# A change to a kernel

A Trainium2 kernel in raw Bass. Each change is traced through the code before it is run; then its result is given, and at the end why.

## The inputs

From the reference program:

~~~python
D_MODEL = 1024
BATCH = 1
SEQ = 1024
DEPTH = 2
DEC_BATCH = 8
DEC_SEQ = 8
PAST_LEN = 2048
PAGE_SIZE = 128
N_A = DEPTH // 2
N_B = DEPTH - N_A
D_RNN = D_MODEL
N_LRU_BLOCKS = 4
LRU_BW = D_RNN // N_LRU_BLOCKS
CONV_W = 4
C_GATE = 8.0
N_HEADS = 16
N_KV_HEADS = 4
HEAD_DIM = 64
GROUP = N_HEADS // N_KV_HEADS
WINDOW = 128
ATTN_BLOCK = WINDOW
N_BUCKETS = 32
MAX_DISTANCE = 128
D_FF = 3 * D_MODEL
FFN_CONV_W = 3
EPS = 1e-6
NEG_INF = -1e30
kernel_name = "yoco_rglru_swa_sink_convffn_step"
~~~

The reference program's inputs, by name, type and shape:

~~~text
x_prompt: float32 [1, 1024, 1024]
x_sample: float32 [8, 8, 1024]
state_lru_h: float32 [1, 8, 1024]
state_lru_conv: float32 [1, 8, 3, 1024]
state_ffn_conv: float32 [2, 8, 2, 3072]
cache_k_win: float32 [8, 128, 4, 64]
cache_v_win: float32 [8, 128, 4, 64]
a_norm: float32 [1, 1024]
a_w_in: float32 [1, 1024, 2048]
a_conv_w: float32 [1, 4, 1024]
a_conv_b: float32 [1, 1024]
a_gate_r_w: float32 [1, 4, 256, 256]
a_gate_r_b: float32 [1, 1024]
a_gate_i_w: float32 [1, 4, 256, 256]
a_gate_i_b: float32 [1, 1024]
a_lambda: float32 [1, 1024]
a_w_out: float32 [1, 1024, 1024]
kv_norm: float32 [1024]
w_kv: float32 [1024, 512]
b_kv: float32 [512]
k_norm: float32 [64]
b_norm: float32 [1, 1024]
w_q: float32 [1, 1024, 1024]
b_q: float32 [1, 1024]
q_norm: float32 [1, 64]
sinks: float32 [1, 16]
w_o: float32 [1, 1024, 1024]
b_o: float32 [1, 1024]
rel_bias: float32 [32, 16]
f_norm: float32 [2, 1024]
f_w_up: float32 [2, 1024, 6144]
f_conv_w: float32 [2, 3, 3072]
f_conv_b: float32 [2, 3072]
f_w_down: float32 [2, 3072, 1024]
~~~

## The kernel

This version passes the check below. Parts that the changes do not touch are left out, as marked.

~~~python
from contextlib import ExitStack
import numpy as np
import concourse.bass as bass
from concourse import mybir
P = 128
F32 = mybir.dt.float32
F32R = mybir.dt.float32r
ACT = mybir.ActivationFunctionType
ALU = mybir.AluOpType
AX_X = mybir.AxisListType.X
ds = bass.ds
D = 1024
SEQ = 1024
DEC_B = 8
DEC_T = 8
NS = DEC_B * DEC_T
T = SEQ + NS
KD = D // P
LRU_BLOCKS = 4
CONV_W = 4
D_FF = 3 * D
FT = D_FF // P
FFN_W = 3
HEADS = 16
KV_HEADS = 4
HD = 64
WIN = 128
# ... lines 28 to 34 left out
CHUNKS = [(0, 384), (384, 384), (768, 320)]
FB = 6
NFB = FT // FB
# ... lines 38 to 41 left out
N_KV = N_F0 + NFB * (FB + KD // 2)
N_Q = N_KV + 2
# ... lines 44 to 46 left out
(C_ANORM, C_CONVW, C_CONVB, C_RB, C_IB, C_LAM, C_KVN, C_BN, C_FN, C_BO, C_BQ, C_BKV, C_SCONV, C_SH) = \
    (0, 1, 5, 6, 7, 8, 9, 10, 11, 13, 14, 15, 16, 40)
NPROW = 48
# ... lines 50 to 52 left out
TB = (T + P - 1) // P
# ... lines 54 to 60 left out
class Tally:
    def __init__(self, eng, sem):
        self.eng, self.sem, self.at = eng, sem, 0
    def mark(self, ins):
        ins.then_inc(self.sem, 1)
        self.at = self.at + 1
    def settle(self):
        self.eng.wait_ge(self.sem, self.at)
def wait(eng, sem, value):
    if not isinstance(value, int) or value > 0:
        eng.wait_ge(sem, value)
def build(nc, A):
    with ExitStack() as ctx:
        def sem(name):
            return ctx.enter_context(nc.semaphore(name))
        base = (nc.sbuf_base + 63) // 64 * 64
        top = [base]
        def at(name, shape, dt, offset):
            return nc.alloc_sbuf_tensor_at(name, shape, dt, offset=offset)
        def take(name, shape, dt):
            offset = top[0]
            top[0] += (int(np.prod(shape[1:])) * 4 + 31) // 32 * 32
            return at(name, shape, dt, offset)
# ... lines 84 to 89 left out
        reg_b = top[0]
# ... lines 91 to 95 left out
        convin = take("convin", [P, 1120], F32)
        y = take("y", [P, T], F32)
        rstd = take("rstd", [P, T], F32)
        t1 = take("t1", [P, T], F32)
        t2 = take("t2", [P, T], F32)
        pcol = take("pcol", [P, KD, NPROW + 4], F32)
# ... lines 102 to 104 left out
        ident = take("ident", [P, P], F32)
        ones = take("ones", [P, P], F32)
        blockones = take("blockones", [P, P], F32)
        epst = take("epst", [P, 1], F32)
        hst = take("hst", [P, 2, 2 * TB], F32)
        qkn = take("qkn", [P, 2], F32)
# ... lines 111 to 116 stand in the diff
        assert top[0] <= nc.sbuf_usable_end, top[0]
        def split_of(big):
            return ([big[:, k, :] for k in range(FB)] + [sc4[:, k, :] for k in range(2)],
                    [big[:, FB + k, :] for k in range(FB)] + [sc4[:, 2 + k, :] for k in range(2)])
        split_a, split_b = split_of(sa), split_of(sb)
        z = at("z", [P, KD, T], F32, reg_b)
        xchi = at("xchi", [P, 2, T], F32R, reg_b + KD * T * 4)
        xclo = at("xclo", [P, 2, T], F32R, reg_b + (KD + 2) * T * 4)
        xcf = at("xcf", [P, 4, T], F32, reg_b + KD * T * 4)
# ... lines 126 to 131 stand in the diff
        vt = at("vt", [P, NB, 256], F32, reg_v)
        bias = at("bias", [P, HEADS, 2 * WIN], F32, reg_x)
        ck = at("ck", [P, DEC_B, 256], F32, reg_x + HEADS * 2 * WIN * 4)
        vp = at("vp", [P, NB - 1, 256], F32, reg_x + HEADS * 2 * WIN * 4)
        kct = at("kct", [P, 2, DEC_B * WIN], F32, reg_x + HEADS * 2 * WIN * 4 + DEC_B * 256 * 4)
# ... lines 137 to 155 left out
        ps = ctx.enter_context(nc.psum_tensor("ps", [P, 8, 512], F32))
        raw_ready = [sem(f"raw_ready{s}") for s in range(2)]
        hi_ready = [sem(f"hi_ready{s}") for s in range(2)]
        lo_ready = [sem(f"lo_ready{s}") for s in range(2)]
        bank_ready = [sem(f"bank_ready{b}") for b in range(6)]
        bank_free = [sem(f"bank_free{b}") for b in range(6)]
        rows_in = [sem(f"rows_in{i}") for i in range(9)]
# ... lines 163 to 169 stand in the diff
        dve_seq = sem("dve_seq")
        pool_seq = sem("pool_seq")
        sq_done = sem("sq_done")
        sq_added = sem("sq_added")
        stat_ready = sem("stat_ready")
        stat_sqrt = sem("stat_sqrt")
        xn_mult = sem("xn_mult")
        xn_hi = sem("xn_hi")
        xn_lo = sem("xn_lo")
        xn_lo_pool = sem("xn_lo_pool")
# ... lines 180 to 255 left out
        def chunk(c):
            return ds(CHUNKS[c][0], CHUNKS[c][1])
        def bank(b, c):
            return ps[:, b, 0:CHUNKS[c][1]]
# ... lines 260 to 273 left out
            return ap.rearrange("p (b c) -> p b c", c=KB)
        def requests(ap):
# ... lines 276 to 296 stand in the diff
        Z_LO_PARTS = 2 * Z_DVE
        Z_HI = 3 * (KD - 2) + 2
        Z_LO = Z_LO_PARTS + 2
        def z_split_by(c, k):
            if c < 2 and k < Z_DVE:
                return z_lo, Z_DVE * c + k + 1
# ... lines 303 to 309 stand in the diff
        def root_buffer(i):
            return rstd if i % 2 else convin
# ... lines 312 to 346 left out
        def job_out(job, bank_no):
# ... lines 348 to 354 left out
            _, tt, h = job
# ... lines 356 to 358 left out
        n_set_act, n_set_dve = (NSET + 1) // 2, NSET // 2
        GROUPS = [(0, 2), (2, 1), (3, 2), (5, 1), (6, 2), (8, 1)]
# ... lines 361 to 364 left out
        def end_out(m):
            q, g = ends[m]
            t0, nt = GROUPS[g]
# ... lines 368 to 440 left out
        def _(eng):
            def token_rows(tt):
                if tt < 8:
                    src, dst = A["x_prompt"][0, tt * P:(tt + 1) * P, :], xrows[:, tt, :]
                else:
                    src, dst = A["x_sample"].rearrange("b t d -> (b t) d"), xrows[0:NS, 8, :]
                eng.dma_start(dst, src).then_inc(rows_in[tt], 16)
# ... lines 448 to 467 left out
            def load(n, s, src, cols):
                if not isinstance(n, int):
                    n = eng.snap(eng.to_reg(n))
                    eng.wait_ge(rows_in[0], 16)
                wait(eng, lo_ready[s], n)
# ... lines 473 to 476 left out
            def gate_load(n, s, w, c):
                if not isinstance(n, int):
                    n = eng.snap(eng.to_reg(n))
                    eng.wait_ge(rows_in[0], 16)
                wait(eng, lo_ready[s], n)
# ... lines 482 to 484 left out
            def conv_loads(c):
                for s in range(2):
                    load(4 * c, s, w_cols(w_in, D + c * 256 + s * P), KD * P)
            def lru_loads(c):
                if not isinstance(c, int):
                    conv_loads(c)
                load(4 * c + 1, 0, w_cols(w_in, c * 256), KD * P)
# ... lines 492 to 503 stand in the diff
                for r, src in ((0, A["f_conv_w"][layer]), (3, A["f_conv_b"][layer:layer + 1, :]),
                               (4, A["state_ffn_conv"][layer].rearrange("b w d -> (b w) d"))):
# ... lines 506 to 626 left out
            for q in range(KD // 2):
# ... lines 628 to 635 left out
                for g in range(3):
                    t0, t1_ = 3 * g, min(3 * g + 3, 8)
# ... lines 638 to 653 left out
        def _(pe):
            pe.wait_ge(const_ready, 4)
            def set_up(first, end):
                for m in range(first, end):
                    job, bk = setup[m], SET_BANK[m]
                    before_m = [i for i in range(m) if SET_BANK[i] == bk]
                    if before_m:
                        pe.wait_ge(tr_act if before_m[-1] % 2 == 0 else tr_dve, before_m[-1] // 2 + 1)
                    if job[0] == "p":
                        pe.wait_ge(prm_in, 16 * N_PRM)
                        for i in range(4):
                            k = 4 * job[1] + i
                            last = pe.transpose(ps[:, bk, i * NPROW:(i + 1) * NPROW], prow[:, k * P:(k + 1) * P],
                                                ident[NS:NS + NPROW, NS:NS + NPROW])
                    elif job[0] == "f":
                        pe.wait_ge(frm_in, 16 * N_FRM)
                        for i in range(12):
                            k = 12 * job[1] + i
                            last = pe.transpose(ps[:, bk, i * NFROW:(i + 1) * NFROW], frow[:, k * P:(k + 1) * P],
                                                ident[0:NFROW, 0:NFROW])
                    else:
                        _, tt, h = job
                        w = P if tt < 8 else NS
                        pe.wait_ge(rows_in[tt], 16)
                        for i in range(4):
                            k = 4 * h + i
                            last = pe.transpose(ps[:, bk, i * w:(i + 1) * w], xrows[0:w, tt, k * P:(k + 1) * P],
                                                ident[0:w, 0:w])
                    last.then_inc(tr_ready, 1)
            def piece(n, s, c, nk, m, before=None, k0=0):
                wait(pe, bank_free[3 * s + c], n)
                out = bank(3 * s + c, c)
                mhi, mlo = m
                for k in range(nk):
                    if before:
                        before(c, k)
                    w = ds((k0 + k) * P, P)
                    pe.matmul(out, whi[s][:, w], mhi[k][:, chunk(c)], start=(k == 0), stop=False)
                    pe.matmul(out, whi[s][:, w], mlo[k][:, chunk(c)], start=False, stop=False)
                    last = pe.matmul(out, wlo[s][:, w], mhi[k][:, chunk(c)], start=False, stop=(k == nk - 1))
                last.then_inc(bank_ready[3 * s + c], 1)
            def unit(n, s, nk, m, before=None, stats_of=None):
                pe.wait_ge(hi_ready[s], n + 1)
                pe.wait_ge(lo_ready[s], n + 1)
# ... lines 698 to 702 left out
            def split_done(p, v=None):
                def before(c, k):
                    if (c, k) == (0, 0):
                        pe.wait_ge(xs_lo, xs_tiles(p) + FB)
                    if k == FB:
                        pe.wait_ge(xs_lo, xs_tiles(p) + FB + 2 * (c + 1))
                    if v is not None and k == 2 and c < 2:
# ... lines 710 to 768 stand in the diff
                unit(4 * c + 1, 0, KD, split_a)
                pe.wait_ge(xc_lo, 2 * c + 2)
                for m in range(2):
                    for s in (1, 0):
                        n = 4 * c + 2 - s
                        pe.wait_ge(hi_ready[s], n + 2)
                        pe.wait_ge(lo_ready[s], n + 2)
# ... lines 776 to 781 left out
            for ks in (range(KD - 2), range(KD - 2, KD)):
                for c in range(3):
                    for s in range(2):
                        if ks[0] == 0:
                            if c == 0:
                                pe.wait_ge(hi_ready[s], N_OUT + 1)
                                pe.wait_ge(lo_ready[s], N_OUT + 1)
# ... lines 789 to 817 left out
            def end_job(m):
# ... lines 819 to 828 left out
                t0, nt = GROUPS[g]
# ... lines 830 to 883 left out
            def place_free(u):
# ... lines 885 to 888 left out
                kind, i, c = turns[m - 2]
# ... lines 890 to 918 left out
            def sides(t, c):
                for kind, i, part in side_jobs(t, c):
                    place_free((kind, i, part))
                    if kind == "h":
                        head_stat(i, part)
                    elif kind == "s":
                        spread(i, part)
                    else:
                        prep_job(i)
            def kv_slots(q):
# ... lines 929 to 938 stand in the diff
                        pe.wait_ge(hi_ready[s], N_KV + 2)
                        pe.wait_ge(lo_ready[s], N_KV + 2)
# ... lines 941 to 947 stand in the diff
                                token_stat(i, part)
                    elif q == 1:
                        pe.wait_ge(hroot, 2)
                        state_job(0, 0)
                        state_job(0, 1)
# ... lines 953 to 959 stand in the diff
                pe.wait_ge(lo_ready[s], n + 1)
                for c in range(3):
                    piece(n, s, c, KD, split_b)
                    sides(t, c)
# ... lines 964 to 1118 left out
        def _(act):
            def set_up(first, end):
                for m in range(first, end, 2):
                    act.wait_ge(tr_ready, m + 1)
                    view, dst = job_out(setup[m], SET_BANK[m])
                    act.activation(dst, view, ACT.Copy).then_inc(tr_act, 1)
            def prep(n, s, cols, phase=""):
                act.wait_ge(raw_ready[s], raw_count_at(n, phase))
                wait(act, bank_ready[3 * s + 2], n)
                act.activation(whi[s][:, 0:cols], raw[s][:, 0:cols], ACT.Copy).then_inc(hi_ready[s], 1)
            def prep_gates(n, s):
                act.wait_ge(raw_ready[s], 16 * (n + 2))
                act.wait_ge(bank_ready[3 * s + 2], n)
                act.activation(whi[s][:, 0:4 * P], raw[s][:, 0:4 * P], ACT.Copy).then_inc(hi_ready[s], 2)
# ... lines 1133 to 1185 stand in the diff
                wait(act, stash_done, stashes)
                for c in range(3):
                    act.wait_ge(bank_ready[3 * s + c], n + 1)
                    lo, w = CHUNKS[c]
# ... lines 1190 to 1194 left out
            def lru_block(c, last):
# ... lines 1196 to 1213 left out
                wait(act, hlast_done, 2 * c)
                wait(act, z_ready, 2 * c)
# ... lines 1216 to 1219 left out
                for m in range(2):
                    for s, col in ((1, C_RB), (0, C_IB)):
                        n, kt = 4 * c + 2 - s + m, 2 * c + m
                        t = gate_tiles(c, m)[1 - s]
                        for ch in range(3):
# ... lines 1225 to 1227 left out
                            act.activation(t[:, chunk(ch)], bank(b, ch), ACT.Sigmoid,
                                           bias=pcol[:, ds(kt, 1), col]).then_inc(bank_free[b], 1)
# ... lines 1230 to 1400 left out
            def sides(t, c):
                for kind, i, part in side_jobs(t, c):
                    if kind == "h":
                        head_root(i, part)
                    elif kind == "p":
                        prep_out(i)
            def biased(m, s):
                act.wait_ge(bank_free[3 * s + 2], N_KV + m + 1)
                bias_s = pcol[:, 2 * m + s, C_BKV:C_BKV + 1]
                if m == 0:
                    act.activation(kf[:, s, KS:KT], kf[:, s, KS:KT], ACT.Identity, bias=bias_s).then_inc(kv_biased, 1)
                    keys = blocks(kf[:, s, 0:KS])[:, :, 1:KB]
                    act.activation(keys, keys, ACT.Identity, bias=bias_s).then_inc(kv_biased, 1)
                else:
                    v = (t1, t2)[s]
                    act.activation(v[:, :], v[:, :], ACT.Identity, bias=bias_s).then_inc(kv_biased, 1)
            act.wait_ge(strip_mm, 1)
            act.activation(strip_sb2[:, :], ps[0:HEADS, 7, 0:FV], ACT.Copy).then_inc(strip_cp, 1)
            for s in range(2):
# ... lines 1420 to 1424 left out
                act.activation(sq[:, 0:SEQ].rearrange("p (b q) -> p b q", b=NB), blocks(kf[:, s, 0:KS])[:, :, 1:KB],
                               ACT.Square).then_inc(hsq, 1)
# ... lines 1427 to 1431 left out
            def first_chunk(k):
# ... lines 1433 to 1435 left out
            def second_chunk(k):
# ... lines 1437 to 1439 left out
                elif k == 3:
                    prep(N_Q, 0, KD * P, "q")
# ... lines 1442 to 1453 stand in the diff
            def query_out(t, c):
                n, b = N_Q + t // 2, 3 * (t % 2) + c
                act.wait_ge(bank_ready[b], n + 1)
                act.activation(qz[:, t, chunk(c)], bank(b, c), ACT.Identity, bias=pcol[:, t, C_BQ:C_BQ + 1])\
                   .then_inc(bank_free[b], 1)
            def query_squares(t):
                act.wait_ge(bank_free[3 * (t % 2) + 2], N_Q + t // 2 + 1)
                if t >= 2:
                    act.wait_ge(hnorm, norms_at(t) + 1)
                act.activation(squares_of(2 + t)[:, 0:T], qz[:, t, :], ACT.Square).then_inc(hsq, 1)
# ... lines 1464 to 1509 left out
            def exps(i):
# ... lines 1511 to 1518 left out
                for j, w in enumerate(rows):
                    ins = act.activation(w, w, ACT.Exp, bias=st[:, 0, j:j + 1], scale=-1.0, accum_out=st[:, 1, j:j + 1])
# ... lines 1521 to 1547 left out
        def _(dve):
            seq = Tally(dve, dve_seq)
            dve.memset(ones[:, :], 1.0 / D).then_inc(const_ready, 1)
            dve.memset(epst[:, :], EPS).then_inc(const_ready, 1)
# ... lines 1552 to 1555 left out
            def set_up(first, end):
                for m in range(first + 1, end, 2):
                    dve.wait_ge(tr_ready, m + 1)
                    view, dst = job_out(setup[m], SET_BANK[m])
                    dve.tensor_copy(dst, view).then_inc(tr_dve, 1)
            def prep(n, s, cols):
                dve.wait_ge(hi_ready[s], n + 1)
                dve.tensor_tensor(wlo[s][:, 0:cols], raw[s][:, 0:cols], whi[s][:, 0:cols].bitcast(F32), ALU.subtract)\
                   .then_inc(lo_ready[s], 1)
            def prep_gates(n, s):
                dve.wait_ge(hi_ready[s], n + 2)
# ... lines 1567 to 1648 stand in the diff
            seq.mark(dve.reciprocal(spt[:, 0, :], spt[:, 0, :]))
            seq.settle()
            seq.mark(dve.tensor_tensor(spt[:, 0, :], spt[:, 0, :], spt[:, 1, :], ALU.mult))
            seq.settle()
            seq.mark(dve.tensor_tensor(spt[:, 1, :], spt[:, 0, :], spt[:, 0, :], ALU.mult))
# ... lines 1654 to 1670 left out
            def conv(taps, hist, w, b, hists, free_banks, n, before):
# ... lines 1672 to 1677 left out
                for i in range(taps):
                    t = taps - 1 - i
                    for o, g, m in ((yp, gp[:, t:t + SEQ], "p"), (ys, gs[:, :, t:t + DEC_T], "s")):
                        if i == 0:
                            ins = dve.tensor_scalar(o, g, w(t), b, ALU.mult, ALU.add)
                        else:
                            ins = dve.scalar_tensor_tensor(o, g, w(t), o, ALU.mult, ALU.add)
# ... lines 1685 to 1774 left out
            def added(n, i, s, c, bias_col):
# ... lines 1776 to 1778 left out
                if bias_col is None:
                    ins = dve.tensor_tensor(xt, bank(b, c), xt, ALU.add)
                else:
                    ins = dve.scalar_tensor_tensor(xt, bank(b, c), pcol[:, ds(2 * i + s, 1), bias_col], xt,
                                                   ALU.add, ALU.add)
                ins.then_inc(bank_free[b], 1)
            def residual(n, i, next_cols, bias_col=None, low=None):
                for s in range(2):
# ... lines 1787 to 1789 left out
                    if low:
                        p, gain, big = low
# ... lines 1792 to 1918 left out
            def token_inverse(i):
                dve.wait_ge(hroot, means_at(i) + 1)
                dve.reciprocal(hst[:, i % 2, :], hst[:, i % 2, :]).then_inc(hinv, 1)
            def spread_norm(i, c):
                dve.wait_ge(hspread, spreads_at(i) + c + 1)
                root = spread_out(i, c)
                if i >= 2:
                    q = qz[:, i - 2, chunk(c)]
                    dve.scalar_tensor_tensor(q, q, qkn[:, 0:1], root, ALU.mult, ALU.mult).then_inc(hnorm, 1)
# ... lines 1928 to 1933 left out
                dve.scalar_tensor_tensor(keys, keys, qkn[:, 1:2], root[:, 0:nb * WIN].rearrange("p (b q) -> p b q", b=nb),
                                         ALU.mult, ALU.mult).then_inc(hnorm, 1)
            def head_norm(i):
                root, q = root_buffer(i), qz[:, i - 2, :]
# ... lines 1938 to 1941 left out
                dve.scalar_tensor_tensor(q, q, qkn[:, 0:1], root[:, 0:T], ALU.mult, ALU.mult).then_inc(hnorm, 1)
            dve.tensor_scalar(qkn[:, 0:1], qkn[:, 0:1], SCALE, None, ALU.mult).then_inc(k_gap, 1)
# ... lines 1944 to 1948 left out
            dve.wait_ge(k_gap, 3)
            dve.wait_ge(hmean, 1)
# ... lines 1951 to 1957 stand in the diff
                for c in range(3):
                    spread_norm(i, c)
            dve.wait_ge(x_saved, 16)
            dve.wait_ge(xn_mult, 24 * 2)
            dve.wait_ge(sink_in, 16 * 17)
            dve.tensor_copy(bias[:, :, WIN - 1:WIN], sinkb[:, :].rearrange("p (h o) -> p h o", o=1)).then_inc(bias_sink, 1)
            for t in range(KD - 1):
# ... lines 1965 to 1967 left out
                if t == KD - 3:
                    dve.wait_ge(prep_cp, N_CK)
                    for a in range(2):
                        ins = dve.memset(kct[:, a, :].rearrange("p (r w) -> p r w", w=WIN)[:, :, 0:1], 0.0)
                    ins.then_inc(cache_gap, 1)
            token_inverse(KD)
            def before_exp(i):
# ... lines 1975 to 1999 left out
                for j, (w, sc, bs) in enumerate(parts):
                    ins = dve.tensor_tensor_reduce(w, sc, bs, -1.0, 3.0e38, ALU.add, ALU.min, st[:, 0, j:j + 1])
# ... lines 2002 to 2055 left out
            def low(k):
                dve.wait_ge(z_hi, Z_HI + k + 1)
                dve.tensor_tensor(split_o[1][k], qz[:, k, :], split_o[0][k].bitcast(F32), ALU.subtract).then_inc(z_lo, 1)
# ... lines 2059 to 2081 left out
        def _(pool):
            seq = Tally(pool, pool_seq)
            seq.mark(pool.memset(ident[:, :], 0.0))
            seq.settle()
            pool.affine_select(out=ident[:, :], in_=ident[:, :], compare_op=ALU.not_equal, fill=1.0, base=0,
                               pattern=[[-1, P]], channel_multiplier=1).then_inc(const_ready, 1)
            def add(v, k, c):
# ... lines 2089 to 2100 stand in the diff
            def sum_squares(v):
                for c in range(3):
                    seq.mark(pool.memset(t2[:, chunk(c)], 0.0))
                seq.settle()
                with pool.Fori(0, KD - 1) as k:
                    for c in range(3):
                        add(v, k, c)
                for c in range(3):
# ... lines 2109 to 2124 stand in the diff
                wait(pool, stash_done, stashes)
                pool.tensor_copy(gs[:, :, 0:hist], src.rearrange("p o (b w) -> p (o b) w", b=DEC_B))\
                    .then_inc(hist_ready, 1)
            def new_state(hist, dst_p, dst_s, b, n):
                gp, gs = sp_view(convin, hist)
# ... lines 2130 to 2133 left out
            def lru_block(c, last):
# ... lines 2135 to 2139 left out
                if last:
                    for ch in range(3):
                        for k in range(Z_DVE if ch < 2 else 0, KD - 2):
                            pool.wait_ge(z_hi, (KD - 2) * ch + k + 1)
                            pool.tensor_tensor(split_a[1][k][:, chunk(ch)], z[:, k, chunk(ch)],
                                               split_a[0][k][:, chunk(ch)].bitcast(F32), ALU.subtract).then_inc(z_lo_pool, 1)
                for m in range(2):
# ... lines 2147 to 2149 left out
                    if not last:
# ... lines 2151 to 2154 left out
                        pool.tensor_tensor(zt, zt, h, ALU.mult).then_inc(z_ready, 1)
                    pool.tensor_copy(lstash[:, ds(kt, 1), 35:36], h[:, SEQ - 1:SEQ].rearrange("p (o t) -> p o t", o=1))
                    pool.tensor_copy(lstash[:, ds(kt, 1), 24:32].rearrange("p o b -> p (o b)"),
                                     requests(h[:, SEQ:T])[:, :, DEC_T - 1]).then_inc(hlast_done, 1)
# ... lines 2159 to 2162 left out
            def ffn(layer):
                base = layer * FT
                with pool.Fori(0, FT) as f:
# ... lines 2166 to 2168 left out
                    gp, _ = sp_view(convin, 2)
                    pool.wait_ge(conv_done, 2 * (KD + g) + 2)
                    pool.tensor_copy(fstash[:, ds(f, 1), 0:2], gp[:, SEQ:SEQ + 2].rearrange("p (o w) -> p o w", o=1))
                    pool.tensor_copy(fstash[:, ds(f, 1), 2:18].rearrange("p o (b w) -> p (o b) w", b=DEC_B),
                                     gs[:, :, DEC_T:]).then_inc(stash_done, 1)
# ... lines 2174 to 2183 stand in the diff
                if i == NB // 2:
                    pool.wait_ge(cv_in, 16)
# ... lines 2186 to 2194 left out
                pool.tensor_tensor(w, w, inv.broadcast_to([P, m, w.shape[2]]), ALU.mult).then_inc(p_ready, 1)
# ... lines 2196 to 2224 left out
    arrays, A = {}, {}
# ... lines 2226 to 2228 left out
        A[name] = nc.dram_tensor(f"in_{name}", a.shape, _mybir.dt.from_np(a.dtype), kind="ExternalInput").ap()
    for name, shape in _OUTS:
        A[name] = nc.dram_tensor(f"out_{name}", shape, _mybir.dt.float32, kind="ExternalOutput").ap()
# ... lines 2232 to 2234 left out
~~~

## The check

Each version is built for the chip and then run in the instruction-level simulator with its race detector on. The run must end, and the outputs must be finite and agree with the reference within bounds. A version can fail by a data race, a semaphore race, a deadlock, NaN or inf, wrong values, a read of memory that it has not written, or a refusal by the build. The simulator fills memory that was never written with NaN and refuses most reads of bytes that still belong to an earlier tile.

## Change 1, to the kernel above

~~~diff
--- before.py
+++ after.py
@@ -111,6 +111,7 @@
         sp = take("sp", [P, 2, KD], F32)
         spt = take("spt", [P, 4, KD], F32)
         h0a = take("h0a", [P, 2, DEC_B], F32)
+        an = take("an", [P, KD], F32)
         sinkb = take("sinkb", [P, HEADS], F32)
         sinks_s = take("sinks_s", [P, KV_HEADS], F32)
         stat = take("stat", [P, 3, 4 * NPB], F32)
@@ -126,6 +127,8 @@
         xrows = at("xrows", [P, 9, D], F32, reg_b)
         prow = xrows[NS:NS + NPROW, 8, :]
         frow = at("frow", [NFROW, D_FF], F32, reg_b + 9 * D * 4)
+        anrow = at("anrow", [KD, P], F32, reg_b + 9 * D * 4 + D_FF * 4)
+        assert 9 * D * 4 + D_FF * 4 + P * 4 <= 2 * FB * T * 4
         qz = at("qz", [P, KD, T], F32, reg_a)
         kf = at("kf", [P, 2, KT], F32, reg_a + KD * T * 4)
         reg_v = reg_a + KD * T * 4 + 2 * KT * 4
@@ -163,7 +166,12 @@
         const_ready = sem("const_ready")
         prm_in = sem("prm_in")
         frm_in = sem("frm_in")
-        sq_dve = sem("sq_dve")
+        an_in = sem("an_in")
+        an_tr = sem("an_tr")
+        an_ready = sem("an_ready")
+        in_root = sem("in_root")
+        in_inv = sem("in_inv")
+        in_spread = sem("in_spread")
         tr_ready = sem("tr_ready")
         tr_act = sem("tr_act")
         tr_dve = sem("tr_dve")
@@ -276,21 +284,19 @@
             return ap.rearrange("p (b t) -> p b t", b=DEC_B)
         def w_cols(w, col):
             return w.rearrange("(k p) n -> p k n", p=P)[:, :, ds(col, P)]
-        setup = [("x", tt, half) for tt in range(3) for half in range(2)]
-        setup += [("x", tt, half) for tt in range(3, 6) for half in range(2)]
-        setup += [("p", half) for half in range(2)]
-        setup += [("x", tt, half) for tt in range(6, 9) for half in range(2)]
-        setup += [("f", half) for half in range(2)]
-        SET_BANK = [0, 1, 2, 3, 4, 5] + [0, 1, 2, 3, 4, 5] + [0, 1] + [2, 1, 4, 5, 2, 1] + [6, 7]
-        SET_END = [6, 14, 20]
-        SQ_ACT = [4, 6, 6]
+        setup = [("x", tt, half) for tt in range(9) for half in range(2)]
+        setup += [(kind, half) for kind in "pf" for half in range(2)]
+        SET_BANK = [0, 1, 2, 3, 4, 5] + [1, 2, 4, 5, 1, 2] + [4, 5, 1, 2, 4, 5] + [7, 7, 6, 7]
+        SET_END = [6, 12, 18]
         NSET = len(setup)
+        in_sums = hst[:, 0, 0:9]
+        N_ROWS = 9
         def sq_base(v):
-            return 0 if v == 0 else 24 * v - 24 + sum(SQ_ACT)
+            return N_ROWS + 24 * (v - 1)
+        def roots_base(v):
+            return 3 * (v - 1)
         def lo_base(u):
-            return 0 if u == 0 else 3 * KD + 3 * KD // 2 * (u - 1)
-        def lo_base_pool(u):
-            return 3 * KD // 2 * (u - 1)
+            return 3 * KD // 2 * u
         def xs_tiles(p):
             return 12 * p
         Z_DVE = 3
@@ -303,7 +309,7 @@
             return z_lo_pool, (KD - 2 - Z_DVE) * c + k + 1 - (Z_DVE if c < 2 else 0)
         def norm_buffer(u, i):
             w = CHUNKS[i // KD][1]
-            if u == 0 or i % 4 < 2:
+            if i % 4 < 2:
                 return y[:, ds((i % 2) * 384, w)]
             return convin[:, ds(8 + (i % 2) * 384, w)]
         BY_TOKEN = (0, 1, KD, KD + 1)
@@ -492,12 +498,13 @@
                 gate_load(4 * c + 1, 1, A["a_gate_r_w"], c)
                 gate_load(4 * c + 2, 0, A["a_gate_i_w"], c)
                 load(4 * c + 3, 1, w_cols(w_in, c * 256 + P), KD * P)
-            for tt in range(6):
+            for tt in range(3):
+                token_rows(tt)
+            eng.dma_start(anrow[:, :], A["a_norm"].rearrange("o (k p) -> (o k) p", p=P)).then_inc(an_in, 16)
+            conv_loads(0)
+            for tt in range(3, 9):
                 token_rows(tt)
             parameter_rows()
-            conv_loads(0)
-            for tt in range(6, 9):
-                token_rows(tt)
             count = 0
             for layer in range(2):
                 o = 20 * layer
@@ -710,59 +717,68 @@
                         stats(v, c + 1)
                 return before
             def stats(v, c):
-                if v == 0:
-                    pe.wait_ge(sq_added, sum(SQ_ACT[:c + 1]))
-                    pe.wait_ge(sq_dve, c + 1)
-                else:
-                    pe.wait_ge(sq_added, sq_base(v) + 22 + c)
+                pe.wait_ge(sq_added, sq_base(v) + 22 + c)
                 if c == 2:
-                    pe.wait_ge(stat_sqrt, 3 * v + 1)
-                out = bank(6 + c % 2, c)
-                last = pe.matmul(out, ones[:, :], t2[:, chunk(c)], start=True, stop=(v > 0))
-                if v == 0:
-                    last = pe.matmul(out, ones[:, :], convin[:, ds(384, CHUNKS[c][1])], start=False, stop=True)
-                last.then_inc(stat_ready, 1)
-            def first_pair(n, m, u, v, slots=None, ready=None):
+                    pe.wait_ge(stat_sqrt, roots_base(v) + 1)
+                pe.matmul(bank(6 + c % 2, c), ones[:, :], t2[:, chunk(c)], start=True, stop=True).then_inc(stat_ready, 1)
+            def first_pair(n, m, u, slots=None, ready=None):
                 ready = ready or normed(u)
-                def first_piece(c, k):
-                    if (c, k) == (0, KD - 2):
-                        stats(0, 1)
-                    if (c, k) == (1, KD // 2):
-                        stats(0, 2)
-                    ready(c, k)
                 for c in range(3):
                     for s in range(2):
                         if c == 0:
                             pe.wait_ge(hi_ready[s], n + 1)
                             pe.wait_ge(lo_ready[s], n + 1)
-                        piece(n, s, c, KD, m, None if s else first_piece if v == 0 and c < 2 else ready)
+                        piece(n, s, c, KD, m, None if s else ready)
                         if slots:
                             slots(2 * c + s)
-                        if (v, c, s) == (0, 0, 0):
-                            set_up(SET_END[1], SET_END[2])
-                        elif (v, c, s) == (0, 0, 1):
-                            pe.wait_ge(tr_act, SET_END[2] // 2)
-                            pe.wait_ge(tr_dve, SET_END[2] // 2)
-                        elif (v, c, s) == (0, 1, 1):
-                            pe.wait_ge(stat_sqrt, 3)
-                            set_up(SET_END[2], NSET)
             def normed(u):
                 def before(c, k):
-                    if k % 2 == 0 and u == 0:
-                        pe.wait_ge(xn_lo, 8 * c + k + 2)
-                    elif k % 2 == 0:
-                        pe.wait_ge(xn_lo, lo_base(u) + 4 * c + k // 2 + 1)
-                        pe.wait_ge(xn_lo_pool, lo_base_pool(u) + 4 * c + k // 2 + 1)
+                    pe.wait_ge(xn_lo if k % 2 == 0 else xn_lo_pool, lo_base(u) + 4 * c + k // 2 + 1)
                 return before
-            set_up(0, SET_END[1] - 2)
-            stats(0, 0)
-            set_up(SET_END[1] - 2, SET_END[1])
-            pe.wait_ge(tr_act, SET_END[1] // 2)
-            pe.wait_ge(tr_dve, SET_END[1] // 2)
+            def root_spread(c):
+                pe.wait_ge(in_inv, c + 1)
+                if c == 1:
+                    pe.wait_ge(an_ready, 1)
+                elif c == 2:
+                    pe.wait_ge(xn_mult, KD)
+                for tt in range(3 * c, 3 * c + 3):
+                    w = P if tt < 8 else NS
+                    last = pe.matmul(ps[:, 6 + c % 2, (tt - 3 * c) * P:(tt - 3 * c) * P + w],
+                                     in_sums[0:w, tt:tt + 1].broadcast_to([w, P]), ident[0:w, 0:w], start=True, stop=True)
+                last.then_inc(in_spread, 1)
+            def first_products():
+                set_up(0, SET_END[0])
+                pe.wait_ge(an_in, 16)
+                pe.transpose(ps[:, 7, 0:KD], anrow[:, :], ident[0:KD, 0:KD]).then_inc(an_tr, 1)
+                root_spread(0)
+                set_up(SET_END[0], SET_END[1])
+                for c in range(3):
+                    for s in range(2):
+                        if c == 0:
+                            pe.wait_ge(hi_ready[s], 1)
+                            pe.wait_ge(lo_ready[s], 1)
+                        if s == 0:
+                            pe.wait_ge(tr_act, SET_END[c] // 2)
+                            pe.wait_ge(tr_dve, SET_END[c] // 2)
+                        def ready(c, k):
+                            if (c, k) == (1, KD - 2):
+                                root_spread(2)
+                            normed(0)(c, k)
+                        piece(0, s, c, KD, split_a, None if s else ready)
+                        if (c, s) == (0, 0):
+                            root_spread(1)
+                            set_up(SET_END[1], SET_END[2])
+                        elif (c, s) == (1, 1):
+                            pe.wait_ge(xn_mult, 2 * KD)
+                            set_up(SET_END[2], SET_END[2] + 1)
+                        elif (c, s) == (2, 0):
+                            set_up(SET_END[2] + 1, SET_END[2] + 2)
+                pe.wait_ge(xn_mult, 3 * KD)
+                set_up(SET_END[2] + 2, NSET)
             xc_split = ([xchi[:, k, :] for k in range(2)], [xclo[:, k, :] for k in range(2)])
             def lru_block(c, first=False):
                 if first:
-                    first_pair(0, split_a, 0, 0)
+                    first_products()
                 else:
                     for s in range(2):
                         unit(4 * c, s, KD, split_a)
@@ -929,10 +945,10 @@
                 if q == 3:
                     pe.wait_ge(strip_in, 32)
                     pe.wait_ge(strip_one, 1)
-                    pe.wait_ge(stat_sqrt, 8)
+                    pe.wait_ge(stat_sqrt, roots_base(2) + 2)
                     pe.matmul(ps[0:HEADS, 7, 0:FV], strip_in_sb[:, FV:FV + HEADS], strip_in_sb[:, 0:FV], start=True,
                               stop=True).then_inc(strip_mm, 1)
-            first_pair(N_KV, split_b, None, 2, kv_slots, split_done(1, 2))
+            first_pair(N_KV, split_b, None, kv_slots, split_done(1, 2))
             for c in range(3):
                 for s in range(2):
                     if c == 0:
@@ -941,7 +957,7 @@
                     piece(N_KV + 1, s, c, KD, split_b)
                     q = 2 * c + s
                     if q == 0:
-                        pe.wait_ge(stat_sqrt, 9)
+                        pe.wait_ge(stat_sqrt, roots_base(2) + 3)
                         pe.wait_ge(strip_cp, 1)
                         for i in range(2):
                             for part in range(3):
@@ -953,7 +969,7 @@
                     elif q >= 3:
                         state_job(0, 2 * (q - 2))
                         state_job(0, 2 * (q - 2) + 1)
-            first_pair(N_Q, split_b, 1, None, lambda q: sides(q % 2, q // 2))
+            first_pair(N_Q, split_b, 1, lambda q: sides(q % 2, q // 2))
             for t in range(2, KD - 1):
                 n, s = N_Q + t // 2, t % 2
                 pe.wait_ge(hi_ready[s], n + 1)
@@ -1133,53 +1149,62 @@
             act.wait_ge(const_ready, 4)
             def apart():
                 act.wait_ge(const_ready, 4)
-            def square(v, k, c):
-                act.wait_ge(sq_added, sq_base(v) + 3 * k + c - 2)
-                act.activation(t1[:, chunk(c)], x[:, k, chunk(c)], ACT.Square).then_inc(sq_done, 1)
             def root(v, c):
-                act.wait_ge(stat_ready, 3 * v + c + 1)
+                act.wait_ge(stat_ready, roots_base(v) + c + 1)
                 act.activation(rstd[:, chunk(c)], bank(6 + c % 2, c), ACT.Sqrt, bias=epst[:, 0:1])\
                    .then_inc(stat_sqrt, 1)
-            def norm_hi(u, v, chunks, m, between=None):
+            def norm_hi(u, chunks, m, between=None):
                 for c in chunks:
                     for k in range(KD):
                         act.wait_ge(xn_mult, 24 * u + 8 * c + k + 1)
                         act.activation(m[0][k][:, chunk(c)], norm_buffer(u, 8 * c + k), ACT.Copy).then_inc(xn_hi, 1)
                         if between:
                             between(k)
-                        if k == (3 if v else 5) and c < 2 and v is not None and (v, c) != (0, 0):
-                            root(v, c + 1)
-                if u > 0 and chunks[-1] == 2:
+                if chunks[-1] == 2:
                     act.wait_ge(xn_lo, lo_base(u + 1))
-                    act.wait_ge(xn_lo_pool, lo_base_pool(u + 1))
-            def squares_in(c, ks):
-                act.wait_ge(tr_act, SET_END[c] // 2)
-                act.wait_ge(tr_dve, SET_END[c] // 2)
-                for k in ks:
-                    i = sum(SQ_ACT[:c]) + k
-                    wait(act, sq_added, i - 1 if i >= 2 else 0)
-                    act.activation(t1[:, ds((i % 2) * 384, CHUNKS[c][1])], x[:, k, chunk(c)], ACT.Square)\
-                       .then_inc(sq_done, 1)
-            set_up(0, SET_END[0])
-            squares_in(0, range(SQ_ACT[0]))
-            set_up(SET_END[0], SET_END[1] - 2)
-            root(0, 0)
-            set_up(SET_END[1] - 2, SET_END[1])
+                    act.wait_ge(xn_lo_pool, lo_base(u + 1))
+            def row_squares(tt):
+                w = P if tt < 8 else NS
+                wait(act, sq_done, tt)
+                act.wait_ge(rows_in[tt], 16)
+                act.activation(t1[0:w, 0:D], xrows[0:w, tt, :], ACT.Square, accum_out=in_sums[0:w, tt:tt + 1]).then_inc(sq_done, 1)
+            def row_roots(c):
+                for tt in range(3 * c, 3 * c + 3):
+                    act.wait_ge(sq_done, tt + 1)
+                for w, t0, t1_ in ((P, 3 * c, min(3 * c + 3, 8)), (NS, 8, 9))[:2 if c == 2 else 1]:
+                    act.activation(in_sums[0:w, t0:t1_], in_sums[0:w, t0:t1_], ACT.Sqrt, scale=1.0 / D,
+                                   bias=epst[0:w, 0:1]).then_inc(in_root, 1)
+            act.activation(spt[:, 0, 0:1], epst[:, 0:1], ACT.Sqrt)
+            row_squares(0)
+            set_up(0, 1)
+            row_squares(1)
+            set_up(2, 3)
+            row_squares(2)
+            row_roots(0)
+            set_up(4, 5)
+            prep(0, 0, KD * P)
             def first_chunk_in(k):
-                if k == 0:
-                    prep(0, 0, KD * P)
-                if k < SQ_ACT[1]:
-                    squares_in(1, [k])
-                if k == SQ_ACT[1]:
+                if k in (1, 3, 5):
+                    row_squares((k - 1) // 2 + 3)
+                elif k in (2, 4, 6):
+                    set_up(SET_END[0] + k - 2, SET_END[0] + k - 1)
+                if k == 6:
+                    row_roots(1)
+                elif k == 7:
                     prep(0, 1, KD * P)
-                    root(0, 1)
-            norm_hi(0, 0, [0], split_a, first_chunk_in)
-            set_up(SET_END[1], SET_END[2])
-            norm_hi(0, 0, [1], split_a, lambda k: squares_in(2, range(SQ_ACT[2])) if k == 3 else None)
-            norm_hi(0, 0, [2], split_a)
-            set_up(SET_END[2], NSET)
+            def second_chunk_in(k):
+                if k < 3:
+                    row_squares(k + 6)
+                elif k == 3:
+                    row_roots(2)
+                elif k < 7:
+                    set_up(SET_END[1] + 2 * (k - 4), SET_END[1] + 2 * (k - 4) + 1)
+            norm_hi(0, [0], split_a, first_chunk_in)
+            norm_hi(0, [1], split_a, second_chunk_in)
+            norm_hi(0, [2], split_a, lambda k: set_up(SET_END[2], SET_END[2] + 1) if k == 3 else None)
             act.wait_ge(sp_ready, 1)
             act.activation(spt[:, 1, :], spt[:, 0, :], ACT.Exp, scale=-1.0).then_inc(sp_exp, 1)
+            set_up(SET_END[2] + 2, NSET)
             def evac_conv(s, n, hist, convs, stashes):
                 gp, gs = sp_view(convin, hist)
                 wait(act, conv_done, convs)
@@ -1442,12 +1467,12 @@
                 elif k == 5:
                     state_copy(0, 4)
                     state_copy(0, 5)
-            norm_hi(1, None, [0], split_b, first_chunk)
-            norm_hi(1, None, [1], split_b, second_chunk)
+            norm_hi(1, [0], split_b, first_chunk)
+            norm_hi(1, [1], split_b, second_chunk)
             prep(N_Q, 1, KD * P, "q")
             state_copy(0, 6)
             state_copy(0, 7)
-            norm_hi(1, None, [2], split_b)
+            norm_hi(1, [2], split_b)
             for s in range(2):
                 biased(1, s)
             act.wait_ge(states_out, 16 * 6)
@@ -1567,82 +1592,72 @@
                 dve.tensor_tensor(wlo[s][:, 0:4 * P], raw[s][:, 0:4 * P], whi[s][:, 0:4 * P].bitcast(F32), ALU.subtract)\
                    .then_inc(lo_ready[s], 2)
             def recip(v, c):
-                dve.wait_ge(stat_sqrt, 3 * v + c + 1)
+                dve.wait_ge(stat_sqrt, roots_base(v) + c + 1)
                 seq.mark(dve.reciprocal(rstd[:, chunk(c)], rstd[:, chunk(c)]))
-            def norm(u, gain, v, chunks, m, between=None):
-                if len(chunks) > 1:
-                    for c in chunks:
-                        norm(u, gain, v, [c], m, between)
-                    return
-                if v and chunks[0] > 0:
-                    recip(v, chunks[0])
-                c = chunks[0]
+            def norm(u, c, m, times, between=None):
                 for j in range(KD + 1):
                     i = 8 * c + j
                     if j < KD:
-                        if j == 0 and v is not None:
-                            seq.settle()
-                        if u == 0 and i >= 2:
-                            dve.wait_ge(xn_lo, i - 1)
-                        elif u > 0 and i >= 4 and i % 2 == 0:
-                            dve.wait_ge(xn_lo, lo_base(u) + i // 2 - 1)
-                        elif u > 0 and i >= 4:
-                            dve.wait_ge(xn_lo_pool, lo_base_pool(u) + i // 2 - 1)
-                        dve.scalar_tensor_tensor(norm_buffer(u, i), x[:, j, chunk(c)],
-                                                 pcol[:, j, gain:gain + 1], rstd[:, chunk(c)], ALU.mult, ALU.mult)\
-                           .then_inc(xn_mult, 1)
+                        if i >= 4:
+                            dve.wait_ge(xn_lo if i % 2 == 0 else xn_lo_pool, lo_base(u) + i // 2 - 1)
+                        times(j, norm_buffer(u, i)).then_inc(xn_mult, 1)
                     if j >= 1:
                         k = j - 1
-                        if u == 0 or k % 2 == 0:
+                        if k % 2 == 0:
                             dve.wait_ge(xn_mult, 24 * u + i)
                             dve.wait_ge(xn_hi, 24 * u + i)
                             dve.tensor_tensor(m[1][k][:, chunk(c)], norm_buffer(u, i - 1),
                                               m[0][k][:, chunk(c)].bitcast(F32), ALU.subtract).then_inc(xn_lo, 1)
                         if between:
                             between(k)
-            def squares_in(c):
+            def norm_in(c, between):
+                dve.wait_ge(in_spread, c + 1)
                 dve.wait_ge(tr_act, SET_END[c] // 2)
                 dve.wait_ge(tr_dve, SET_END[c] // 2)
-                wait(dve, stat_ready, c)
-                w = CHUNKS[c][1]
-                part, total = convin[:, 0:w], convin[:, 384:384 + w]
-                for k in range(SQ_ACT[c], KD):
-                    seq.mark(dve.tensor_tensor(part if k > SQ_ACT[c] else total, x[:, k, chunk(c)], x[:, k, chunk(c)], ALU.mult))
-                    seq.settle()
-                    if k > SQ_ACT[c]:
-                        ins = dve.tensor_tensor(total, total, part, ALU.add)
-                        if k < KD - 1:
-                            seq.mark(ins)
-                            seq.settle()
-                        else:
-                            ins.then_inc(sq_dve, 1)
+                def times(j, out):
+                    return dve.scalar_tensor_tensor(out, x[:, j, chunk(c)], an[:, j:j + 1], bank(6 + c % 2, c),
+                                                    ALU.mult, ALU.mult)
+                norm(0, c, split_a, times, between)
+            def row_inverse(c):
+                dve.wait_ge(in_root, c + 1 + (c == 2))
+                if c < 2:
+                    dve.reciprocal(in_sums[:, 3 * c:3 * c + 3], in_sums[:, 3 * c:3 * c + 3]).then_inc(in_inv, 1)
+                    return
+                dve.reciprocal(in_sums[:, 6:8], in_sums[:, 6:8])
+                dve.reciprocal(in_sums[0:NS, 8:9], in_sums[0:NS, 8:9]).then_inc(in_inv, 1)
             set_up(0, SET_END[0])
-            squares_in(0)
-            set_up(SET_END[0], SET_END[1])
-            recip(0, 0)
+            dve.wait_ge(an_tr, 1)
+            dve.tensor_copy(an[:, :], ps[:, 7, 0:KD]).then_inc(an_ready, 1)
+            row_inverse(0)
+            dve.wait_ge(an_ready, 1)
             def first_chunk_in(k):
                 if k == 0:
                     prep(0, 0, KD * P)
-                elif k == 2:
-                    squares_in(1)
-                elif k == KD - 1:
+                elif k in (3, 4, 5):
+                    set_up(SET_END[0] + 2 * (k - 3), SET_END[0] + 2 * (k - 3) + 2)
+                elif k == 7:
+                    row_inverse(1)
                     prep(0, 1, KD * P)
-            dve.wait_ge(tr_act, SET_END[1] // 2)
-            dve.wait_ge(tr_dve, SET_END[1] // 2)
-            norm(0, C_ANORM, 0, [0], split_a, first_chunk_in)
-            recip(0, 1)
-            set_up(SET_END[1], SET_END[2])
-            norm(0, C_ANORM, 0, [1], split_a, lambda k: squares_in(2) if k == 3 else None)
-            recip(0, 2)
-            norm(0, C_ANORM, 0, [2], split_a)
-            set_up(SET_END[2], NSET)
-            dve.wait_ge(sq_dve, 3)
+            def second_chunk_in(k):
+                if k in (1, 2, 3):
+                    set_up(SET_END[1] + 2 * (k - 1), SET_END[1] + 2 * (k - 1) + 2)
+                elif k == 5:
+                    row_inverse(2)
+            norm_in(0, first_chunk_in)
+            norm_in(1, second_chunk_in)
+            norm_in(2, None)
+            set_up(SET_END[2], SET_END[2] + 2)
+            dve.wait_ge(xn_lo, lo_base(1))
+            dve.wait_ge(xn_lo_pool, lo_base(1))
             seq.mark(dve.memset(convin[:, 0:CONV_W - 1], 0.0))
+            dve.wait_ge(tr_act, SET_END[2] // 2 + 1)
+            dve.wait_ge(tr_dve, SET_END[2] // 2 + 1)
             lam = pcol[:, :, C_LAM]
             seq.mark(dve.tensor_scalar(spt[:, 2, :], lam, -1.0, 0.0, ALU.mult, ALU.max))
             seq.mark(dve.tensor_scalar(spt[:, 3, :], lam, 0.0, None, ALU.max))
             seq.settle()
             dve.tensor_tensor(spt[:, 0, :], spt[:, 2, :], spt[:, 3, :], ALU.add).then_inc(sp_ready, 1)
+            set_up(SET_END[2] + 2, NSET)
             dve.wait_ge(sp_exp, 1)
             seq.mark(dve.tensor_scalar(spt[:, 0, :], spt[:, 1, :], 2.0, None, ALU.add))
             seq.settle()
@@ -1951,7 +1966,10 @@
             for c in range(3):
                 for s in range(2):
                     kv_out(1, s, c)
-                norm(1, C_BN, None, [c], split_b, lambda k: prep(N_Q, 0, KD * P) if (c, k) == (1, 4) else None)
+                norm(1, c, split_b,
+                     lambda j, out: dve.scalar_tensor_tensor(out, x[:, j, chunk(c)], pcol[:, j, C_BN:C_BN + 1],
+                                                             rstd[:, chunk(c)], ALU.mult, ALU.mult),
+                     lambda k: prep(N_Q, 0, KD * P) if (c, k) == (1, 4) else None)
                 if c == 1:
                     prep(N_Q, 1, KD * P)
             for i in range(2):
@@ -2089,12 +2107,12 @@
                 pool.wait_ge(sq_done, sq_base(v) + 3 * k + c + 1)
                 pool.wait_ge(sq_added, sq_base(v) + 3 * k + c - 2)
                 pool.tensor_tensor(t2[:, chunk(c)], t2[:, chunk(c)], t1[:, chunk(c)], ALU.add).then_inc(sq_added, 1)
-            def norm_lo(u, c):
+            def norm_lo(u, c, m):
                 for k in range(1, KD, 2):
                     pool.wait_ge(xn_mult, 24 * u + 8 * c + k + 1)
                     pool.wait_ge(xn_hi, 24 * u + 8 * c + k + 1)
-                    pool.tensor_tensor(split_b[1][k][:, chunk(c)], norm_buffer(u, 8 * c + k),
-                                       split_b[0][k][:, chunk(c)].bitcast(F32), ALU.subtract).then_inc(xn_lo_pool, 1)
+                    pool.tensor_tensor(m[1][k][:, chunk(c)], norm_buffer(u, 8 * c + k),
+                                       m[0][k][:, chunk(c)].bitcast(F32), ALU.subtract).then_inc(xn_lo_pool, 1)
             def bias_table():
                 pool.dma_start(strip_in_sb[0:BUCKETS, FV:FV + HEADS], A["rel_bias"]).then_inc(strip_in, 16)
                 pool.dma_start(strip_in_sb[:, 0:FV], A["onehot"]).then_inc(strip_in, 16)
@@ -2109,16 +2127,12 @@
                     add(v, KD - 1, c)
                 if v == 2:
                     bias_table()
-            for i, (c, k) in enumerate((c, k) for c in range(3) for k in range(SQ_ACT[c])):
-                t = t1[:, ds((i % 2) * 384, CHUNKS[c][1])]
-                pool.wait_ge(sq_done, i + 1)
-                if k == 0:
-                    pool.tensor_copy(t2[:, chunk(c)], t).then_inc(sq_added, 1)
-                else:
-                    pool.wait_ge(sq_added, i)
-                    pool.tensor_tensor(t2[:, chunk(c)], t2[:, chunk(c)], t, ALU.add).then_inc(sq_added, 1)
-            pool.wait_ge(tr_act, n_set_act)
-            pool.wait_ge(tr_dve, n_set_dve)
+            for c in range(3):
+                norm_lo(0, c, split_a)
+            pool.wait_ge(sq_done, N_ROWS)
+            pool.memset(t2[:, 0:1], 0.0).then_inc(sq_added, N_ROWS)
+            pool.wait_ge(tr_act, SET_END[2] // 2 + 1)
+            pool.wait_ge(tr_dve, SET_END[2] // 2 + 1)
             def history(hist, src, convs, stashes):
                 _, gs = sp_view(convin, hist)
                 wait(pool, conv_done, convs)
@@ -2174,10 +2188,12 @@
             pool.wait_ge(z_ready, KD)
             pool.wait_ge(hlast_done, KD)
             sum_squares(1)
+            pool.wait_ge(tr_act, n_set_act)
+            pool.wait_ge(tr_dve, n_set_dve)
             ffn(0)
             sum_squares(2)
             for c in range(3):
-                norm_lo(1, c)
+                norm_lo(1, c, split_b)
             pool.wait_ge(prep_tr, N_CK)
             pool.memset(vp[:, :, :], 0.0).then_inc(vp_zero, 1)
             for i in range(NSTEP):
~~~

### Trace

1. Hunks in order.
- SBUF: `an` [P, KD] is taken. `anrow` [KD, P] is placed behind `frow` in reg_b, with an assert.
- Semaphores: `sq_dve` is dropped; `an_in`, `an_tr`, `an_ready`, `in_root`, `in_inv`, `in_spread` are added.
- Tables: `setup` becomes 18 x jobs, then p0, p1, f0, f1. New SET_BANK, SET_END = [6, 12, 18]. `in_sums` is a view of `hst`. New `sq_base`, `roots_base`, `lo_base`; `norm_buffer` is the same for both u.
- DMA: rows 0-2, anrow, conv_loads(0), rows 3-8, parameters.
- PE: `stats` simplified, `root_spread` and `first_products` new, banks 0-7. Later stat_sqrt values are renumbered.
- ACT: `row_squares`, `row_roots`, new interleaving of `set_up`.
- DVE: `norm`, `norm_in`, `row_inverse`, with PSUM banks 6/7 as an input.
- Pool: `norm_lo` now also for u = 0, a bulk increment of `sq_added`, moved waits on tr_act/tr_dve.

2. New sums. `row_squares(tt)` writes `in_sums[0:w, tt:tt+1]` as its accumulator and increments sq_done. `row_roots(c)` waits sq_done up to 3c+3. in_root reaches 1, 2, then 4, as c = 2 has two activations; DVE waits `c + 1 + (c == 2)` = 1, 2, 4. Column 8 is touched only on NS partitions by each reader. `hst` holds 18 columns per half, so nine fit. No unwritten byte is read here.

3. `root_spread`. Stationary [w, P] is one column broadcast and moving is `ident[0:w, 0:w]`, so out[m, n] = s[n], with w columns per tile. For c = 2 the widths are 128 + 128 + 64 = 320, as in CHUNKS[2]. DVE then multiplies x (SBUF) by `an` (pointer scalar) and a bank: one PSUM tensor input, which the Trainium skill's PSUM page allows.

4. Banks 6 and 7. The anrow transpose uses bank 7; root_spread(1), also bank 7, waits an_ready 1, which follows the DVE copy. root_spread(2) on bank 6 waits xn_mult 8, after all chunk 0 multiplies. Job 18 on bank 7 follows xn_mult 16; job 19 waits tr_act 10, which is job 18; job 20 on bank 6 follows xn_mult 24; job 21 waits tr_dve 10, which is job 19. These close.

5. Does chunk 0 deadlock? PE runs jobs 6-11 on banks 1, 2, 4, 5, 1, 2. Job 10 waits tr_act 4, which is job 6, copied by ACT at k = 2 (needs xn_mult 3). Job 11 waits tr_dve 4, which is job 7, copied by DVE at k = 3. DVE takes job 11 at k = 5. row_inverse(1) at k = 7 needs in_root 2, from ACT k = 6, which needs xn_mult 7. DVE prep(0, 1) needs ACT k = 7 with xn_mult 8, already issued. No cycle.

6. Does chunk 1 deadlock? PE runs jobs 12-17 on banks 4, 5, 1, 2, 4, 5 after piece (c, s) = (0, 0). Job 16 waits tr_act 7 (job 12), copied by ACT in `second_chunk_in(4)` after xn_mult 13. DVE `second_chunk_in(3)` waits tr_ready 18 for job 17, but its j = 4 multiply, giving xn_mult 13, was issued first. Job 17 waits tr_dve 7 (job 13), done at DVE k = 1. No cycle.

7. Are the banks of jobs 12-17 free of their readers before the pieces write them? `piece` writes bank 3*s + c. Its guard is `wait(pe, bank_free[3 * s + c], n)` with n = 0, which emits nothing. So only the tr waits and `ready` can guard.
- (0, 0) and (0, 1): banks 0 and 3. Jobs 0 and 3 are covered by tr_act 3 and tr_dve 3.
- (1, 0): bank 1. The last job in bank 1 is job 14, since SET_BANK[12..17] = 4, 5, 1, 2, 4, 5. Job 14 is even, so ACT copies it as the eighth tr_act increment (0, 2, 4, 6, 8, 10, 12, 14).
- PE waits `pe.wait_ge(tr_act, SET_END[c] // 2)` = 12 // 2 = 6, meaning job 10. The strongest earlier wait is tr_act 7, from job 16's bank 4. Neither covers job 14.

8. Could `ready` cover it? Before k = 0, `normed(0)(1, 0)` waits xn_lo 5. DVE makes that increment at j = 1 of chunk 1 after xn_hi 9, which is ACT's k = 0 activation. ACT copies job 14 in `second_chunk_in(5)`: `set_up(SET_END[1] + 2 * (k - 4), ...)` = set_up(14, 15), after its k = 5 activation, xn_hi 14. For k = 1 the wait is xn_lo_pool 5 (xn_hi 10), k = 2 xn_lo 6 (xn_hi 11), k = 4 xn_lo 7 (xn_hi 13), k = 5 xn_lo_pool 7 (xn_hi 14, issued before the copy). Only from k = 6 on, through xn_lo 8 and xn_hi 15, does the wait come behind the copy. The hi_ready/lo_ready waits for s = 1 rest on chunk 0 work. So the start=True matmul at k = 0 writes bank 1 with nothing ordering it after ACT's read of job 14's transposes.

9. How likely in time? PE passes job 16 once ACT has done k = 4, then issues the rest and 24 matmuls of piece (0, 1); ACT needs roughly two more activations to reach the copy. The copy probably wins by the clock, so the values may be right, but no semaphore says so. The PSUM page says two engines on one bank and quadrant must be semaphore-guarded.

10. The other banks. Bank 4 for (1, 1): job 16 is copied by ACT at k = 6, and PE at k = 7 of piece (1, 0) waited xn_lo_pool 8, needing xn_hi 16, behind that copy. Banks 2 and 5 in chunk 2 wait for tr 9 on both engines, covering jobs 15 and 17. The removed wait, `pe.wait_ge(tr_dve, SET_END[2] // 2)` after piece (0, 1), was what formerly guarded bank 1; the new ones at chunk 1 count only to 6.

11. Remaining counts. `lo_base(1)` = 12 matches 4 per chunk on both DVE and Pool. sq_base(1) = 9 matches nine row squares and the Pool increment of N_ROWS. roots_base(1) = 0 matches no stat_sqrt before v = 1. For convin, DVE's memset waits both lo counts at 12. These close.

12. The only fault found is the unordered pair on PSUM bank 1: PE's first chunk 1 matmul against ACT's copy of job 14. It exists on every schedule as a missing order. No deadlock or bad operand precedes it. The forecast is a data race; the chance of passing rests on the detector judging by simulated time alone.

Verdict before the run: it fails with a data race (chance of passing: 20 in 100).

### Result

The version failed with a data race.

~~~text
PsumBankConflict: PSUM bank conflict (core 0): PE WRITE(ps) and the earlier Activation READ(ps) both use PSUM bank 1, partitions 0-31, and nothing orders them: the earlier instruction is Activation instruction #38 and engine PE is only synchronized with Activation instructions through #36.
Prior Instruction I-7595 : ACT Activation wait:S[tr_ready]>=15 out=[dt.float32@x_49_set+896:[[8704, 128], [1088, 4], [1, 128]]] in=[dt.float32@ps_set+512:[[4096, 128], [1, 512]], 0, 1, 0] func=ActivationFunctionType.Copy  update:S[tr_act]++1
Current Instruction I-809 :  PE Matmult wait:S[xn_lo]>=5 out=[dt.float32@ps_set+512:[[4096, 128], [1, 384]]] in=[dt.float32r@sa_50_set+384:[[13056, 128], [1, 384]], dt.float32r@whi0_55_set:[[1024, 128], [1, 128]]] start_tensor_calc=True stop_tensor_calc=False tile_size=(128, 128) tile_position=(0, 0) 
~~~

## Trying a fix

Steps 7 and 8 found it: Activation instruction #38, waiting tr_ready 15, is job 14's copy, the eighth tr_act increment; PE's Matmult waiting xn_lo 5 starts piece (1, 0) in bank 1. PE knows Activation only through #36. Its chunk 1 wait must count 8, not 6.

~~~diff
--- before.py
+++ after.py
@@ -759,5 +759,5 @@
                             pe.wait_ge(lo_ready[s], 1)
                         if s == 0:
-                            pe.wait_ge(tr_act, SET_END[c] // 2)
+                            pe.wait_ge(tr_act, SET_END[c] // 2 + 2 * (c == 1))
                             pe.wait_ge(tr_dve, SET_END[c] // 2)
                         def ready(c, k):
~~~

The waits become 3, 8 and 9, so job 14's copy precedes the bank 1 write. The copy needs xn_mult 14; DVE first needs job 17, which PE has already issued, and root_spread(1) is also behind PE, so no cycle forms. Bank 4 stays covered through xn_lo_pool 8, banks 2 and 5 by the counts of 9. No count or space total changes. The remaining risk is a later fault, hidden so far, in left-out code. Chance of passing: 85 in 100.

The patched version passed the check.

The run confirms the count of 8 for this check; the patched version was not run on a chip. The patch cures the fault and adds no more order than bank 1 needs, because job 14 is exactly the eighth ACT copy. It gives up an overlap: the first matmuls of piece (1, 0) now also wait for the copy in `second_chunk_in(5)`. The printed code shows no other bank to mend.

## Why change 1 failed

The deciding rule is that two engines on one PSUM bank and quadrant need an order between them that semaphores make, directly or through a chain of waits; the Trainium skill's PSUM page asks for a semaphore guard there. Before the change, the waits for `SET_END[2] // 2` = 10 on both engines after piece (0, 1) protected bank 1. A chip is exposed too: a collision error with wrong data, or an overwritten transpose. Whether timing hits it is not run.

The trace in hindsight. Steps 7 and 8 decided it, and they hold. The result settles step 9's doubt: the checker judges by semaphore order and not by the likely clock. The patched version ran to the end, so the absence of deadlock in steps 5 and 6 and the later counts of step 11 are borne out with the raised wait in place.

To carry over. When set-up jobs are reassigned to PSUM banks or a bulk wait is lowered, take for each bank the last job that uses it before the matmul, find which engine copies it out and at what count, and compare that with the count PE has waited for. If that count is too low, look for another wait of PE that can only pass behind the copy, as xn_lo_pool 8 does for bank 4; the pair is unordered only if there is none.
